# A change to a kernel

A Trainium2 kernel in Tile. Each change is traced through the code before it is run; then its result is given, and at the end why.

## The inputs

From the reference program:

~~~python
D_MODEL = 1024
BATCH = 1
SEQ = 512
DEPTH = 1
CHUNK = 128
A_GROUPS = 8
A_WIDTH = 1024
A_GROUP_DIM = A_WIDTH // A_GROUPS
N_HEADS = 8
N_KV_HEADS = 2
HEAD_DIM = 128
IDX_HEADS = 8
IDX_DIM = 64
TOPK_MAX = 256
Q_BLOCK = 128
ROPE_THETA = 500000.0
ROT_DIM = HEAD_DIM // 4
IDX_ROT_DIM = IDX_DIM // 4
D_FF = -(-8 * D_MODEL // (3 * 256)) * 256
EPS = 1e-6
NEG_INF = -1e30
IN_SIZES = (A_WIDTH, A_WIDTH, N_HEADS * HEAD_DIM, N_KV_HEADS * HEAD_DIM,
            N_KV_HEADS * HEAD_DIM, IDX_HEADS * IDX_DIM, IDX_DIM, IDX_HEADS,
            D_MODEL, D_MODEL)
IN_COLS = sum(IN_SIZES)
kernel_name = "hybrid_gated_gmlp_dsa_block"
_drawn_inputs = setup_inputs
def setup_inputs(seed: int = 0) -> dict:
    key = jax.random.key(seed)
    ks = jax.random.split(key, 24)
    f32 = jnp.float32
    nrm = lambda k_, shape, scale: jax.random.normal(k_, shape, f32) * scale
    d = D_MODEL
    x = jax.random.normal(ks[0], (BATCH, SEQ, d), f32)
    c = jax.random.normal(ks[1], (BATCH, d), f32)
    offset = jax.random.randint(ks[2], (BATCH, 1), 0, 1024, dtype=jnp.int32)
    positions = offset + jnp.arange(SEQ, dtype=jnp.int32)[None, :]
    return {
        "x": x,
        "c": c,
        "positions": positions,
        "w_ada": nrm(ks[3], (DEPTH, d, 6 * d), 0.5 * d ** -0.5),
        "b_ada": nrm(ks[4], (DEPTH, 6 * d), 0.02),
        "norm1_g": 1.0 + nrm(ks[5], (DEPTH, d), 0.02),
        "w_in": nrm(ks[6], (DEPTH, d, IN_COLS), d ** -0.5),
        "gmlp_ln_g": 1.0 + nrm(ks[7], (DEPTH, A_WIDTH), 0.02),
        "gmlp_ln_b": nrm(ks[8], (DEPTH, A_WIDTH), 0.02),
        "gmlp_w_s": nrm(ks[9], (DEPTH, A_GROUPS, CHUNK, CHUNK), 0.5 * CHUNK ** -0.5),
        "gmlp_b_s": 1.0 + nrm(ks[10], (DEPTH, A_GROUPS, CHUNK), 0.02),
        "idx_k_ln_g": 1.0 + nrm(ks[11], (DEPTH, IDX_DIM), 0.02),
        "idx_k_ln_b": nrm(ks[12], (DEPTH, IDX_DIM), 0.02),
        "w_proj_a": nrm(ks[13], (DEPTH, A_WIDTH, d), A_WIDTH ** -0.5),
        "w_proj_b": nrm(ks[14], (DEPTH, N_HEADS * HEAD_DIM, d), (N_HEADS * HEAD_DIM) ** -0.5),
        "w_out": nrm(ks[15], (DEPTH, d, d), d ** -0.5),
        "norm2_g": 1.0 + nrm(ks[16], (DEPTH, d), 0.02),
        "w_ffn_in": nrm(ks[17], (DEPTH, d, 2 * D_FF), d ** -0.5),
        "w_ffn_out": nrm(ks[18], (DEPTH, D_FF, d), D_FF ** -0.5),
        "final_norm_g": 1.0 + nrm(ks[19], (d,), 0.02),
    }
def setup_inputs(seed=0):
    import zlib
    import numpy as np
    out = dict(_drawn_inputs(seed))
    spreads = {}
    factors = {'b_ada': 2.858,
     'norm1_g': 8.0,
     'gmlp_ln_g': 8.0,
     'gmlp_ln_b': 8.0,
     'gmlp_b_s': 8.0,
     'idx_k_ln_g': 8.0,
     'idx_k_ln_b': 8.0,
     'norm2_g': 8.0,
     'final_norm_g': 2.837}
    for name, (base, spread) in spreads.items():
        noise = np.random.default_rng([zlib.crc32(name.encode()), seed]).standard_normal(out[name].shape)
        drawn = base * np.exp(spread * noise) if base else spread * noise
        out[name] = __import__('jax').numpy.asarray(drawn.astype(out[name].dtype))
    for name, factor in factors.items():
        out[name] = (out[name] * factor).astype(out[name].dtype)
    return out
~~~

## The kernel

This version passes the check below. Parts that the changes do not touch are left out, as marked.

~~~python
import math
from collections import deque
from contextlib import ExitStack
import concourse.bass as bass
import concourse.tile as tile
from concourse import mybir
from concourse._compat import with_exitstack
F32 = mybir.dt.float32
F32R = mybir.dt.float32r
I32 = mybir.dt.int32
AF = mybir.ActivationFunctionType
OP = mybir.AluOpType
AX = mybir.AxisListType
S = 512
# ... lines 15 to 23 left out
def block_kernel(ctx: ExitStack, tc: tile.TileContext, x, x_t, c_row, positions, w_ada_t, w_first, w_in, w_blocks,
# ... lines 25 to 27 left out
    T, V, A, P, SY = nc.tensor, nc.vector, nc.scalar, nc.gpsimd, nc.sync
    ctx.enter_context(tc.manual_schedule())
    tiny = ctx.enter_context(tc.tile_pool(name="tiny", bufs=1))
    base = ctx.enter_context(tc.tile_pool(name="base", bufs=1))
    psum = ctx.enter_context(tc.tile_pool(name="psum", bufs=1, space=bass.MemoryType.PSUM))
    x, out = x[0], out[0]
    w_in, w_ffn_in, w_ffn_out = w_in[0], w_ffn_in[0], w_ffn_out[0]
# ... lines 35 to 61 left out
        return tuple(base.tile([128, 1088], F32R, name=t, tag=t, bufs=3)[:, off:off + 1024].rearrange(
            f"p ({' '.join(letters)}) -> p {' '.join(letters)}", **dict(zip(letters[1:], dims[1:])))
            for t in ("hi", "lo"))
# ... lines 65 to 68 left out
    def add_m(dma, fn, early=False, mid=True):
        stream.append(dict(kind="m", fn=fn, dma=dma, early=early, mid=not early and mid))
        return len(stream) - 1
    def issue(i):
# ... lines 73 to 77 left out
        elif e["kind"] == "m" and e["mid"]:
            raw = (base if e["mid"] == "acc" else mid).tile([128, 1024], F32, name="mraw", tag=e["mid"], bufs=1)
        else:
            raw = base.tile([128, 1024], F32, name="raw", tag="raw", bufs=RAWB)
# ... lines 82 to 89 left out
        k0, nk, n = e["kts"][0], len(e["kts"]), e["n"]
        src = e["src"][k0 * 128:(k0 + nk) * 128, :]
# ... lines 92 to 97 left out
    def prep(i):
        e = stream[i]
        if e["kind"] == "m":
            e["fn"](e["raw"])
# ... lines 102 to 105 left out
        elif isinstance(e["where"], tuple):
# ... lines 107 to 111 left out
            V.tensor_copy(hi[:, :m], e["raw"][:, :m])
# ... lines 113 to 119 left out
    def ensure(upto):
        upto = min(upto, len(stream) - 1, st["limit"] - 1)
        while True:
            for i in range(st["prep"], min(st["prep"] + 16, len(stream), st["limit"])):
# ... lines 124 to 127 left out
                elif stream[i]["kind"] == "w" or not stream[i]["mid"]:
# ... lines 129 to 133 left out
    def room(i):
        e = stream[i]
        pend = stream[st["prep"]:i]
        if e["kind"] == "m" and e["early"]:
            return sum(p["kind"] == "m" for p in pend) < 8
        if e["kind"] == "m" and e["mid"]:
            return all(p["kind"] == "w" for p in pend) and len(pend) <= 1
        return sum(p["kind"] == "w" or not (p["early"] or p["mid"]) for p in pend) < RAWB
# ... lines 142 to 155 left out
    mid = mid_stack.enter_context(tc.tile_pool(name="mid", bufs=1))
# ... lines 157 to 160 left out
    base.tile([128, 16], F32, name="fill")
    scb = base.tile([128, D], F32, name="scb")
    vmid.tile([128, 16], F32, name="fill")
    def s2pair(k, dt=F32R, name="s2"):
        return at_line(base, f"S2_{k}", (2, S), dt, f"{name}{k}")
    G1 = tiny.tile([128, 2, 8], F32, name="G1")
    Gc = tiny.tile([128, 2, 16], F32, name="Gc")
    GG = {2: tiny.tile([128, 8], F32, name="GG2"), 5: tiny.tile([128, 8], F32, name="GG5")}
    pc = []
    def dot(sec, kt, col, bias, after=lambda: None):
        def dma(raw):
            SY.dma_start(raw, w_ada_t[sec * D + kt * 128:sec * D + (kt + 1) * 128, :])
        def fn(raw):
            for o, c in ((slice(0, 512), pc[0]), (slice(512, D), pc[1])) if (sec, kt) == (0, 0) else ((slice(0, D), scb),):
                V.tensor_tensor_reduce(out=raw[:, o], in0=raw[:, o], in1=c, scale=1.0,
                                       scalar=col if o.start else bias, op0=OP.mult, op1=OP.add, accum_out=col)
            after()
        return dma, fn
    def mod_w(kt):
        o = slice(kt, kt + 1)
        yield dot(0, kt, G1[:, 0, o], bsh1[:, o])
        yield dot(1, kt, G1[:, 1, o], bsc1[:, o])
    def mod_sec(sec):
        for kt in range(8):
            o = slice(kt, kt + 1)
            if sec == 3:
                yield dot(3, kt, Gc[:, 1, 8 + kt:9 + kt], bsh2[:, o])
            elif sec == 4:
                yield dot(4, kt, Gc[:, 1, o], bsc2[:, o],
                          (lambda: V.tensor_mul(Gc[:, 1, 0:8], Gc[:, 1, 0:8], n2c)) if kt == 7 else lambda: None)
            else:
                yield dot(sec, kt, GG[sec][:, o], bgate[sec][:, o],
                          (lambda: sec_done.append((sec, tick[0] + 2))) if kt == 7 else lambda: None)
    def group(src, c0, n=256, K=8, mods=None, pool=False, where=None, nm=1, mraw="A2"):
        ids = []
        for k0 in range(0, K, 4):
            ids.append(add_w(src, list(range(k0, min(K, k0 + 4))), c0, n,
                             P if pool == 2 or pool and k0 % 8 == 0 else V, where.pop(0) if where else None))
            for _ in range(nm if isinstance(nm, int) else nm[k0 // 4]):
                m = next(mods, None) if mods is not None else None
                if m is not None:
                    add_m(*m, mid=mods is mm_ and (mraw[k0 // 4] if isinstance(mraw, tuple) else mraw))
        return ids
    W1M, W1 = [], []
    mods1 = [mod_w(kt) for kt in range(8)]
    for c in "00w11w22w33w44w55w66w77w":
        if c == "w":
            W1.append(add_w(w_first, [len(W1)], 0, D, "later"))
        else:
            W1M.append(add_m(*next(mods1[int(c)]), True))
    W_Q = [group(w_in, 3584 + 256 * g) for g in range(2)]
    W_VKI = [add_w(w_in, kts, ((3328, 256), (4096, 72)), 328) for kts in ([0, 1, 2], [3, 4, 5], [6, 7])]
    W_Q += [group(w_in, 2048 + 256 * 3)]
    def mods_mid():
        for sec in (2, 3, 4):
            yield from mod_sec(sec)
# ... lines 217 to 224 stand in the diff
        for n, add, k in ((1, 0, 0), (3, 0, 1), (1, 1, 1), (3, 1, 2), (2, 0, None), (2, 1, 2), (4, 0, None), (4, 1, 3)):
# ... lines 226 to 241 stand in the diff
    stream[W_GB[1][0]]["lo"] = V
    W_PB = [group(w_pb, 256 * g, mods=mm_, nm=((0, 1), (1, 1), (1, 0), (0, 0))[g], mraw="k_hi") for g in range(4)]
    W_O = [add_w(w_o, [k0, k0 + 1], 512 * h, 512, V, where) for h, k0, where in
           ((0, 4, ("S2_0", "S2_1")), (0, 6, ("S2_4", "S2_5")), (1, 4, ("S2_2", "S2_3")), (1, 6, ("S2_6", "S2_7")))]
    mg = mod_sec(5)
    wh = ["E5", "E6", "E0", "E1"]
    W_F = [group(w_ffn_in, c, where=wh) for c in (0, DFF)]
    st["limit"] = len(stream)
    KZ = ([0, 1, 2, 3, 4, 5, 6, 7, 12, 13, 20], [8, 9, 10, 11, 16, 17, 18, 19, 14, 15, 21])
    NZ = 6
    rsd = dram.tile([8, 128], F32, name="rsd")
    wsum = {n: dram.tile([11 * 128, 512], F32, name=f"wsum{n}") for n in (1, 2, 3, 4)}
    gdr = {n: dram.tile([8, 128], F32, name=f"gdr{n}") for n in (2, 5)}
    W_Z = {}
    def add_z(key):
        W_Z[key] = []
        for c in range(NZ):
            if key in wsum:
                src, k0, c0 = wsum[key], 2 * c, 0
            else:
                src, k0, c0 = w_ffn_out, KZ[key[0]][2 * c], key[1] * 512
            W_Z[key].append(add_w(src, [k0, k0 + 1][:1 + (c < 5)], c0, 512,
                                  where=("S2_4", "S2_5") if (key, c) == ((1, 1), NZ - 1) else None))
    for key in ((0, 0), 1, 2, (1, 0), 3, 4, (1, 1)):
        add_z(key)
    def wsum_steps():
        def step(c, *moves):
            n_ = 256 if c < 5 else 128
            o = slice(256 * c, 256 * c + n_)
            def fn():
                for n, add, src in moves:
                    if isinstance(src, tuple):
                        k = KZ[src[0]][2 * c] * 128
                        src = w_ffn_out[k:k + n_, 512 * src[1]:512 * src[1] + 512]
                    else:
                        src = wsum[src][o]
                    if add:
                        P.dma_start(wsum[n][o], src, accum_op=OP.add)
                    else:
                        P.dma_start(wsum[n][o], src)
            return fn
        parts = [[step(c, *m) for m in (
            ((1, 0, (0, 0)), (3, 0, (0, 1))), ((1, 1, (0, 1)), (3, 1, (1, 1))), ((2, 0, 1),), ((2, 1, (1, 1)),),
            ((4, 0, 2),), ((4, 1, (1, 0)),))] for c in range(NZ)]
        order = sum(parts, [])
        return [fn for k in range(0, len(order), 4) for fn in order[k:k + 4] + [None]]
    wsteps = wsum_steps()
    def wstep():
        fn = wsteps.pop(0) if wsteps else None
        if fn:
            k = 20 + sum(w is not None for w in wsteps)
# ... lines 293 to 295 left out
            fn()
    assert next(mm_, None) is None
# ... lines 298 to 302 left out
    xT = [mid.tile([128, 4, S], F32, name=f"xT{i}", tag=f"P{i}", bufs=1) for i in range(2)]
# ... lines 304 to 323 left out
    def t512(name, dt=F32):
        return base.tile([128, 512], dt, name=name, tag="t512", bufs=3)
# ... lines 326 to 334 left out
    ch = chain.append
    ch(lambda: V.tensor_copy(posf, posi))
    ch(lambda: V.tensor_scalar(ang, posf, freq, None, op0=OP.mult))
    ch(lambda: V.tensor_scalar(nl, ang, float(1.0 / (2 * math.pi)), MAGIC, op0=OP.mult, op1=OP.add))
    ch(lambda: V.tensor_scalar(nl, nl, -MAGIC, None, op0=OP.add))
    ch(lambda: V.tensor_scalar(nh, nl, MAGIC * 2048.0, None, op0=OP.add))
    ch(lambda: V.tensor_scalar(nh, nh, -MAGIC * 2048.0, None, op0=OP.add))
    ch(lambda: V.tensor_sub(nl, nl, nh))
    for pi, which in ((0, nh), (0, nl), (1, nh), (1, nl), (2, nh), (2, nl), (3, nh)):
        ch(lambda pi=pi, which=which: V.scalar_tensor_tensor(ang, which, -TWO_PI[pi], ang, op0=OP.mult, op1=OP.add))
    for cmp, sgn in ((OP.is_gt, -1.0), (OP.is_lt, 1.0)):
        ch(lambda cmp=cmp, sgn=sgn: V.tensor_scalar(t0, ang, -sgn * math.pi, sgn * 2 * math.pi, op0=cmp, op1=OP.mult))
        ch(lambda: V.tensor_add(ang, ang, t0))
    ch(lambda: V.tensor_scalar(ang, ang, 3.1415925, -3.1415925, op0=OP.min, op1=OP.max))
    ch(lambda: V.scalar_tensor_tensor(nl, ang, -1.0, ang, op0=OP.mult, op1=OP.max))
    ch(lambda: V.tensor_scalar(nl, nl, -1.0, math.pi / 2, op0=OP.mult, op1=OP.add))
    sn = mid.tile([128, 4, 128], F32, name="sn", tag="A2", bufs=1)
    tab = {"i": mid.tile([128, 2, S], F32, name="tab_i", tag="G2", bufs=1),
           "q": mid.tile([128, 2, S], F32, name="tab_q", tag="k_lo", bufs=1)}
# ... lines 354 to 392 left out
    def sw(k, dt, name):
        return base.tile([128, 4, S], dt, name=name, tag=f"SW{k}", bufs=1)
# ... lines 395 to 401 left out
        A.activation(hT[kt][0], src, AF.Identity, scale=g, bias=sh)
        between()
        A.activation(xk[kt], src, AF.Identity, scale=g, bias=sh)
# ... lines 405 to 420 left out
        A.activation(junk, xt[i], AF.Square, accum_out=r1[:, i:i + 1])
# ... lines 422 to 495 left out
    kf = mid.tile([128, 2, S], F32, name="kf", tag="k_hi", bufs=1)
    qif = [mid.tile([128, 2, S], F32, name=f"qif{i}", tag=f"G{i}", bufs=1) for i in range(2)]
    qi_h = [s2pair(k, F32R, "qih") for k in (0, 1)]
    qi_l = [s2pair(k, F32R, "qil") for k in (2, 3)]
    qf = [base.tile([128, 2, S], F32, name=f"qf{g}", tag=f"X{g}", bufs=1) for g in range(4)]
# ... lines 501 to 507 left out
    rq0 = mid.tile([128, 2, S], F32, name="rqt", tag="A0", bufs=1)
    rqt = [rq0[:, 0], mid.tile([128, S], F32, name="rqt", tag="A1", bufs=1), rq0[:, 1]]
# ... lines 510 to 533 left out
    def k_b():
        kv.extend((mid.tile([128, 2, S], F32R, name="k_hi", tag="k_lo", bufs=1),
                   base.tile([128, 2, S], F32R, name="k_lo", tag="gate", bufs=1)))
# ... lines 537 to 540 left out
    def h_part(key):
        t, th = {"S1": (0, 1), "S2": (0, 0), "S3": (1, 1), "S4": (1, 0), "A11": (0, 0), "A21": (0, 1),
                 "A12": (1, 0), "A22": (1, 1)}[key]
        return xT[t][:, :, 256 * th:256 * th + 256]
# ... lines 545 to 593 left out
    ki_t = mid.tile([128, 2, S], F32R, name="ki_t", tag="A3", bufs=1)
# ... lines 595 to 601 left out
    def ki_a():
        p = kp[0]
        kr.append(base.tile([128, S], F32, name="kr", tag="acc", bufs=1))
        A.activation(kr[0], p, AF.Identity, scale=igc, bias=ibc)
# ... lines 606 to 650 left out
    def run_bg(us):
        while bg and us > 0:
            cost, fn = bg.popleft()
            fn()
# ... lines 655 to 658 left out
            if per_chunk:
                per_chunk()
            hi, lo = get(i, ahead)
            kts = stream[i]["kts"]
            for j, kt in enumerate(kts):
                for m in range(2):
                    cc = slice(m * 128, (m + 1) * 128)
                    mm3(pb[m][:, t0:], (hi[:, j, cc], lo[:, j, cc]), tuple(t[:, t0:] for t in rhs[kt]), kt == 0,
                        kt == K - 1)
                if midway and j == 1:
                    midway()
            if step:
                step()
            if i == W_PB[3][-1]:
                sec_tasks(True)
            if i == ids[-1]:
                evac(pb)
            if post:
                post()
            sec_tasks()
    def opt_a_mm(o, tk, hi, lo, kts, lhs, K, first=True):
        for j, kt in enumerate(kts):
            a = tuple(t[:, tk * 128:(tk + 1) * 128] for t in lhs[kt])
            mm3(o, a, (hi[:, j], lo[:, j]), kt == 0 and first, kt == K - 1, skip_group_check=True)
    GB_ = [0]
    def nbanks():
        GB_[0] ^= 1
        return (0, 1) if GB_[0] else (2, 3)
    iu = [0, 0]
    def idx_accs():
        while iu[1] < iu[0]:
            idx_acc(units[iu[1]])
            iu[1] += 1
    def idx_mms(n):
        while iu[0] < 24 and n:
            idx_mm(units[iu[0]])
            iu[0] += 1
            n -= 1
    qstep = [0, 0]
    QT = {0: [lambda: rows_in(0), lambda: h_sum("S1"), lambda: h_sum("S2")],
          1: [lambda: rows_in(1), lambda: h_sum("S4"), lambda: h_hi("S2"), lambda: h_lo("S2")],
          2: [lambda: qi_a(0), lambda: h_sum("S3")],
          3: [lambda: qi_b(0, 1), lambda: qi_a(1), lambda: qi_b(0, 0)],
          4: [lambda: qi_b(1, 1), lambda: qi_a(2), lambda: qi_b(1, 0)],
          5: [lambda: qi_b(2, 1), lambda: qi_a(3), lambda: qi_b(2, 0)],
          6: [lambda: qi_b(3, 1), lambda: qi_b(3, 0), lambda: rows_a(0), lambda: rows_b(0)],
          7: [ki_stats, ki_norm]}
    def q_tasks():
        s = qstep[0]
# ... lines 708 to 714 stand in the diff
        pv.extend(bank(b, f"pv{i}") for i, b in enumerate((4, 5, 6, 7)))
        for ci, i in enumerate(W_VKI):
            q_tasks()
            hi, lo = get(i)
            kts = stream[i]["kts"]
            for tk in range(4):
                for j, kt in enumerate(kts):
                    a = tuple(t[:, tk * 128:(tk + 1) * 128] for t in hT[kt])
                    mm3(pv[tk][:, :328], a, (hi[:, j], lo[:, j]), kt == 0, kt == 7)
    def q_mid():
        if qstep[0] - 1 == 8:
            ki_T()
            ki_a()
            ki_b()
    def q_evac(g):
        def ev(pb):
            for m in range(2):
                if g < 2:
                    A.activation(qif[g][:, m, 128:], pb[m][:, 128:], AF.Copy)
                else:
                    A.activation(qf[3][:, m], pb[m], AF.Copy)
        return ev
    for g in range(3):
        if g == 2:
            vki()
        opt_b(W_Q[g], 8, hT, ((0, 1), (2, 3), (2, 3))[g], q_evac(g), q_tasks, None, q_mid, t0=0 if g > 1 else 128)
    rows_in(2)
    vg = []
    late = {}
    def load_wn():
        late["wn"] = mid.tile([128, 8, 128], F32, name="wn", tag="A1", bufs=1)
        P.dma_start(late["wn"], gmlp_w_n)
    def mask_wn():
        P.affine_select(late["wn"], late["wn"], pattern=[[0, 8], [-1, 128]], compare_op=OP.is_ge, fill=0.0, base=0,
                        channel_multiplier=1)
    def row_sums():
        for g in range(8):
            w = late["wn"][:, g]
            A.activation(w, w, AF.Copy, accum_out=sm[:, g:g + 1])
    def rs_out():
        p = bank(4, "rsT")
        T.transpose(p[:8, :128], sm[:, 0:8], ident)
        gr = tiny.tile([128, 128], F32, name="gr", tag="gr", bufs=1)
        A.activation(gr[:8], p[:8, :128], AF.Copy)
        A.dma_start(rsd, gr[:8])
    def rs_in():
        late["bsb"] = mid.tile([128, 8, 128], F32, name="bsb", tag="A3", bufs=1)
        P.dma_start(late["bsb"].rearrange("p a n -> p (a n)"), rows_bcast(rsd, D))
    def rs_scale():
        for m in range(8):
            b = late["bsb"][:, m]
            A.activation(b, b, AF.Copy, scale=lnbc[:, m:m + 1])
    def add_bs():
        P.dma_start(late["bsb"].rearrange("p a n -> p (a n)"), rows_bcast(gmlp_b_s, D), accum_op=OP.add)
    def load_ws():
        late["wmT"] = mid.tile([128, 8, 128], F32, name="wmT", tag="A2", bufs=1)
        P.dma_start(late["wmT"], gmlp_w_s)
    def mask_ws():
        P.affine_select(late["wmT"], late["wmT"], pattern=[[0, 8], [1, 128]], compare_op=OP.is_ge, fill=0.0, base=0,
                        channel_multiplier=-1)
    VT = {0: [load_ws, lambda: rows_a(1), lambda: rows_b(1)],
          1: [load_wn, lambda: h_hi("S1"), lambda: h_hi("S4"), lambda: h_lo("S1"), lambda: h_lo("S4")],
          2: [lambda: rows_a(2), lambda: rows_b(2), lambda: h_hi("S3")],
          3: [lambda: h_lo("S3"), mask_wn],
          4: [row_sums],
          5: [mask_ws]}
    for _ in range(16):
        bg.append((1.4, topk_max))
        bg.append((1.4, topk_replace))
    for i in (3, 2, 1):
        bg.append((0.5, lambda i=i: topk_end(i)))
    mva = tiny.tile([128, 4, 2], F32, name="mva")
    rva = sm[:, 12:16]
    def ln_v(tk, h):
        V.bn_stats(bst[:, tk, h * 6:h * 6 + 6], vg[tk // 2][:, tk % 2, h * 512:(h + 1) * 512])
        if h:
            V.bn_aggr(mva[:, tk], bst[:, tk, 0:12])
    vs = 0
    for h in range(2):
        pb = [bank(k, "pav") for k in range(4)]
# ... lines 795 to 802 stand in the diff
                run_bg(2.0)
            if vs in (5, 6):
                for tk in (2 * vs - 10, 2 * vs - 9):
                    ln_v(tk, 0)
            vs += 1
            hi, lo = get(i)
            for tk in range(4):
                opt_a_mm(pb[tk], tk, hi, lo, stream[i]["kts"], hT, 8)
            idx_mms(4 if vs > 2 else 3)
            if vs == 7:
                rs_out()
        if not vg:
            vg.extend(mid.tile([128, 2, D], F32, name=f"vg{i}", tag=f"P{i}", bufs=1) for i in range(2))
        for tk in range(4):
            A.activation(vg[tk // 2][:, tk % 2, h * 512:(h + 1) * 512], pb[tk], AF.Gelu_apprx_tanh)
    nmr = sm[:, 56:60]
    def ln_v2(tk):
        v = vg[tk // 2][:, tk % 2]
        A.activation(v, v, AF.Identity, scale=rva[:, tk:tk + 1], bias=nmr[:, tk:tk + 1])
    S2P = [s2pair(k, F32R, "y") for k in range(8)]
    yT = [(S2P[m // 2][:, m % 2], S2P[4 + m // 2][:, m % 2]) for m in range(8)]
    mixb = [0]
    mp = {}
    def mix_mm(m):
        p = mp[m] = bank(4 + mixb[0] % 3, "mix")
        mixb[0] += 1
        for n in range(4):
            T.matmul(p[:, n * 128:(n + 1) * 128], vg[n // 2][:, n % 2, m * 128:(m + 1) * 128], late["wmT"][:, m],
                     start=True, stop=True)
    ylate, ylow = [], []
    def mix_ev(m):
        u, p = ub[m], mp[m]
        y = t512("y")
        V.scalar_tensor_tensor(y.rearrange("p (a n) -> p a n", a=4), p.rearrange("p (a n) -> p a n", a=4),
                               lngc[:, m:m + 1], late["bsb"][:, m, None, :].to_broadcast([128, 4, 128]),
                               op0=OP.mult, op1=OP.add)
        V.tensor_mul(y, y, u)
        def hi():
            A.activation(yT[m][0], y, AF.Copy)
            ylow.append(lambda: V.tensor_sub(yT[m][1], y, f(yT[m][0])))
# ... lines 843 to 849 stand in the diff
        for m in AT.get(s, []):
            mix_mm(m)
        while ylate and ylate[0][0] < s:
            ylate.pop(0)[1]()
    def au_tasks():
        s = austep[0]
        austep[0] += 1
        if s == 0:
            assert iu[1] == 24
            for tk in range(4):
                ln_v(tk, 1)
            rstd(rva, mva[:, :, 1], 4, 1.0)
# ... lines 862 to 873 stand in the diff
            mix_ev(m)
        while zlate:
# ... lines 876 to 891 stand in the diff
            u = mid.tile([128, 2, S], F32, name="u", tag="A1" if g % 2 else "A0", bufs=1)
            for m in range(2):
# ... lines 894 to 900 stand in the diff
    SCALE = 128 ** -0.5
    def at_split(u, apart=False):
        i, hp = aun[u]
        if i == 0:
            return lambda: None
        qh = mid.tile([128, 2, 128], F32R, name="qh", tag="qh", bufs=2)
        ql = mid.tile([128, 2, 128], F32R, name="ql", tag="ql", bufs=2)
        AS["q", u] = (qh, ql)
        src = qf[hp][:, :, i * 128:(i + 1) * 128]
        A.activation(qh, src, AF.Copy)
        if apart:
            return lambda: V.tensor_sub(ql, src, f(qh))
        V.tensor_sub(ql, src, f(qh))
    part = []
    sig = {}
    pa_last = []
    def pa_evac(g):
        def ev(pb):
            if not part:
                part.extend(mid.tile([128, 4, S], F32, name=f"part{i}", tag=f"P{i}", bufs=1) for i in range(2))
            def mul():
                for m in range(2):
                    k = 2 * g + m
                    V.tensor_mul(part[k // 4][:, k % 4], pb[m], sig[k])
            if g < 3:
                mul()
            else:
                pa_last.append(mul)
        return ev
    X_STEPS = (("A11", 0, True), ("S1", 3, True), ("S2", 1, False), ("A12", 0, False), ("S3", 2, False),
               ("S4", 1, False), ("A22", 2, False))
    def xround(r, evac):
        Z, kept = {}, {}
        def two(t):
            return t.rearrange("p (a n) -> p a n", a=2)
        def seed_(d, a):
            Z[d] = two(bank(d, "zx"))
            A.activation(Z[d], Z[a], AF.Copy, scale=-1.0)
        def keep_(a):
            kept[a] = two(t512("zk"))
            A.activation(kept[a], Z[a], AF.Copy)
        for p, (key, z, start) in enumerate(X_STEPS):
            hi, lo = get(W_X[r][p])
            au_tasks()
            if start:
                Z[z] = two(bank(z, "zx"))
            parts = [(j, m, slice(128 * m, 128 * m + 128), h_block(key, j)) for j in range(4) for m in range(2)]
            for j, m, cc, (hh, hl) in parts:
                T.matmul(Z[z][:, m], hi[:, j, cc], hh, start=start and j + m == 0, stop=False, skip_group_check=True)
                T.matmul(Z[z][:, m], hi[:, j, cc], hl, start=False, stop=False, skip_group_check=True)
            for j, m, cc, (hh, hl) in parts:
                T.matmul(Z[z][:, m], lo[:, j, cc], hh, start=False, stop=j == 3, skip_group_check=True)
            if p == 0:
                seed_(1, 0)
            elif p == 1:
                keep_(3)
            elif p == 2:
                seed_(2, 1)
                zlate.append(lambda: V.tensor_add(Z[1], Z[1], kept[3]))
            elif p == 3:
                evac(0, Z[0])
            elif p == 4:
                keep_(2)
                zlate.append(lambda: (V.tensor_sub(Z[3], Z[3], kept[2]), evac(3, Z[3])))
            elif p == 5:
                evac(1, Z[1])
# ... lines 967 to 985 stand in the diff
    S2B = [s2pair(k, F32R, "yb") for k in range(8)]
    yb = [(S2B[m // 2][:, m % 2], S2B[4 + m // 2][:, m % 2]) for m in range(8)]
    def at_qk(u):
        i, hp = aun[u]
        nn = (i + 1) * 128
        g = hp // 2
        for e in range(2):
            p = bank(2 + e, "qk")
            if i == 0:
                T.matmul(p[:, :nn], qf[hp][:, e, :nn], k_pl[:, g], start=True, stop=True)
                AS["s", u, e] = p
                continue
            qh, ql = AS["q", u]
            mm3(p[:, :nn], (qh[:, e], ql[:, e]), (k_hi[:, g, :nn], k_lo[:, g, :nn]), True, True)
            AS["s", u, e] = p
    def at_soft_a(u):
        i, hp = aun[u]
        n = (i + 1) * 128
        if u % 3 == 2:
            pt = [t512("pt"), t512("pt")]
        else:
            t = mid.tile([128, 2, S], F32, name="pt", tag=f"A{u % 3}", bufs=1)
            pt = [t[:, 0], t[:, 1]]
        mx = tiny.tile([128, 8], F32, name="mx", tag="mx", bufs=3)
        for e in range(2):
            V.tensor_tensor_reduce(out=pt[e][:, :n], in0=AS["s", u, e][:, :n], in1=sco[i], scale=1.0,
                                   scalar=-3.4e38, op0=OP.add, op1=OP.max, accum_out=mx[:, e:e + 1])
        V.tensor_scalar(mx[:, 2:4], mx[:, 0:2], -SCALE, None, op0=OP.mult)
        AS["p", u] = (pt, mx)
    def at_exp(u):
        i, hp = aun[u]
        n = (i + 1) * 128
        pt, mx = AS["p", u]
        for e in range(2):
            A.activation(pt[e][:, :n], pt[e][:, :n], AF.Exp, scale=SCALE, bias=mx[:, 2 + e:3 + e],
                         accum_out=mx[:, 4 + e:5 + e])
    def at_soft_b(u):
        i, hp = aun[u]
        n = (i + 1) * 128
        pt, mx = AS["p", u]
        V.reciprocal(mx[:, 6:8], mx[:, 4:6])
    dgs = []
    def at_diag(u):
        if not dgs:
            dgs.append(base.tile([128, 4, 2, 128], F32, name="dg", tag="hs4", bufs=1))
        mx = AS["p", u][1]
        AS["d", u] = dgs[0][:, u % 4]
        for e in range(2):
            A.activation(AS["d", u][:, e], ident, AF.Copy, scale=mx[:, 6 + e:7 + e])
    def at_T(u):
        i, hp = aun[u]
        pt, _ = AS["p", u]
        th = mid.tile([128, 4, 2, 128], F32R, name="th", tag="A2", bufs=1)
        tl = mid.tile([128, 4, 2, 128], F32R, name="tl", tag="A3", bufs=1)
        AS["t", u] = (th, tl)
        ev = []
        for s0 in range(0, i + 1, 2):
# ... lines 1043 to 1048 left out
            o = th[:, s0:s0 + ns].rearrange("p s e n -> p (s e n)")
# ... lines 1050 to 1052 left out
    def at_pv(u):
        i, hp = aun[u]
        th, tl = AS["t", u]
        g = hp // 2
        p = bank(6, "pv")
        for s in range(i + 1):
            mm3(p[:, :256], (v_hi[:, s, g * 128:(g + 1) * 128], v_lo[:, s, g * 128:(g + 1) * 128]),
                (th[:, s].rearrange("p e n -> p (e n)"), tl[:, s].rearrange("p e n -> p (e n)")),
# ... lines 1061 to 1086 left out
    for s in range(NU + 3):
# ... lines 1088 to 1091 left out
        if s < NU:
            at_qk(s)
            at_soft_a(s)
            if s == 0:
                pa_last[0]()
                at_split(2)
# ... lines 1098 to 1103 left out
        low = at_split(s + 2, True) if 0 < s < NU - 2 else lambda: None
# ... lines 1105 to 1111 left out
    for g in range(4):
        A.activation(gbt[g], gbt[g], AF.Sigmoid)
# ... lines 1114 to 1120 left out
    def o_issue(*which):
        for name, kh, h, tag in (("B11", 0, 0, "A1"), ("B12", 0, 1, "A0"), ("B22", 1, 1, "A2"), ("B21", 1, 0, "k_hi")):
            if name not in which:
                continue
            t = oraw[name] = mid.tile([128, 2, S], F32, name="oraw", tag=tag, bufs=1)
            SY.dma_start(t, w_o[kh * 256:kh * 256 + 256, h * 512:h * 512 + 512].rearrange("(j p) n -> p j n", p=128))
    def o_w(key, src):
        if key in OW:
            ow[key] = tuple((vmid if t[0] == "v" else mid).tile([128, 2, S], F32R, name="ow", tag=t, bufs=1)
                            for t in OW[key])
        else:
            ow[key] = pair((2, S))
# ... lines 1133 to 1135 left out
    def m_block(key):
        k, th = {"A11": (0, 0), "S2": (0, 0), "S3": (0, 0), "A21": (0, 1), "S1": (0, 1), "S4": (0, 1),
                 "A12": (2, 0), "A22": (2, 1)}[key]
        return part[0][:, k:k + 2, th * 256:(th + 1) * 256]
# ... lines 1140 to 1150 left out
    def m_low(k0):
        for k in (k0, k0 + 1):
# ... lines 1153 to 1177 left out
    def o_step():
        for fn in O_STEPS.pop(0):
            fn()
# ... lines 1181 to 1202 left out
    def row_rstd(tk):
        V.tensor_reduce(r2[:, tk:tk + 1], ss2[:, tk], op=OP.add, axis=AX.X)
# ... lines 1205 to 1216 left out
    def norm2_T(half):
        if half:
            h2w = sw(0, F32, "h2f")
        for kh in range(2):
            HB[kh, half] = [at_line(base, f"S2_{(kh * 2 + half) * 2 + e}", (4, 256), F32R, "h2", 192) for e in range(2)]
            if half == 0:
                t = ffn[0].tile([128, 4, 256], F32, name="h2f", tag=f"F{kh}", bufs=1)
                h2f["t", kh, 0] = [t[:, 0:2], t[:, 2:4]]
            else:
                h2f["t", kh, 1] = [h2w[:, kh * 2 + q].rearrange("p (a n) -> p a n", a=2) for q in range(2)]
# ... lines 1227 to 1245 left out
    def s_issue(q):
# ... lines 1247 to 1251 left out
        for kh in range(2):
            if both is not None:
                t = both[:, kh]
            elif q % 2 and kh:
                t = ffn[0].tile([128, 4, 2, 128], F32, name="raw", tag="F0" if q > 0 else "E5", bufs=1)
            else:
                t = base.tile([128, 4, 2, 128], F32, name="raw", tag="raw", bufs=RAWB)
            SY.dma_start(t.rearrange("p j a n -> p j (a n)"),
                         w_ffn_in[kh * 512:(kh + 1) * 512, c0:c0 + 256].rearrange("(j p) n -> p j n", p=128))
# ... lines 1261 to 1286 left out
            V.tensor_sub(d["A"][1], A11, f(d["A"][0]))
# ... lines 1288 to 1354 left out
    ffn.append(ctx.enter_context(tc.tile_pool(name="ffn", bufs=1)))
# ... lines 1356 to 1363 left out
    for half in range(2):
        for h in range(2):
# ... lines 1366 to 1385 left out
            elif (half, h) == (0, 1):
# ... lines 1387 to 1395 left out
            elif (half, h) == (1, 0):
# ... lines 1397 to 1416 left out
    def gtile(m):
        if m not in gq:
            n = 4 if m < 20 else 2
            t = (sw((2, 3, 0)[m // 4], F32, "gq") if m < 12 else
                 ffn[0].tile([128, n, S], F32, name="gq", tag=("E5", "E6", "F1")[(m - 12) // 4], bufs=1))
# ... lines 1422 to 1439 left out
    def t_diff(q, *ns):
        b11, b21, b12, b22 = (h2f["t", kh, th][q] for th in range(2) for kh in range(2))
        for n in ns:
            V.tensor_sub(*((b11, b12, b11), (b12, b22, b12), (b22, b22, b11), (b21, b21, b22))[n])
    def t_split(n):
        kh, th = ((0, 0), (1, 1), (0, 1), (1, 0))[n - 1]
        t = at_line(ffn[0], ("E2", "E4", "E3", "E7")[n - 1], (2, 4, 256), F32R, "tb", 192)
        for q in range(2):
            split(t[:, 0, 2 * q:2 * q + 2], t[:, 1, 2 * q:2 * q + 2], h2f["t", kh, th][q])
        TB[n] = (t[:, 0], t[:, 1])
    mgl = list(mg)
# ... lines 1451 to 1462 left out
    AT_ = {"A11": (0, 0), "A21": (0, 1), "A12": (1, 0), "A22": (1, 1), "S1": (0, 1), "S4": (0, 1), "S2": (0, 0),
           "S3": (0, 0)}
    def a_part(name, c):
        kh, th = AT_[name]
        t = gz[((0, 1, 3, 5), (2, 4, 3, 5))[kh][c]]
        if c >= 2:
            n = 4 - c
            t = t[:, n * kh:n * kh + n]
        return t[:, :, th * 256:(th + 1) * 256]
    def a_hi(key, c):
# ... lines 1473 to 1478 left out
        elif c == 2:
            t = at_line(base if h[0] == "S" else ffn[0], h, (4, 256), F32R, "za")
            t = (t[:, 0:2], t[:, 2:4])
        elif h[0] == "S":
# ... lines 1483 to 1503 left out
    for half in range(2):
        o = slice(half * 256, (half + 1) * 256)
        for w in range(2):
            for ci, i in enumerate(W_F[w]):
# ... lines 1508 to 1513 left out
                if half == 0 and w == 1 and ci == 0:
                    low = norm2_T(1)
                    for fn in low[:3]:
                        fn()
# ... lines 1518 to 1536 left out
    for q in range(-2, NQ):
# ... lines 1538 to 1568 left out
        for fn in pre[0][1:]:
            fn()
# ... lines 1571 to 1576 left out
        for fn in pre[1]:
            fn()
# ... lines 1579 to 1600 left out
        left.append(lambda fn=out_direct, p=R[2]: fn(1, p))
# ... lines 1602 to 1611 left out
    assert not wsteps
# ... lines 1613 to 1641 left out
    def zprod(k, ka, kw, start, tasks, ahead=2):
        if start:
            Z[k] = [bank(ZB[k][e], "pfo") for e in range(2)]
        for c, i in enumerate(W_Z[kw][:len(tasks)]):
            w = get(i, ahead if c == NZ - 1 else 2)
            for fn in tasks[c]:
                fn()
# ... lines 1649 to 1678 left out
    def res_(tk, h, g=True):
        def fn():
# ... lines 1681 to 1683 left out
        return fn
# ... lines 1685 to 1716 left out
    ch = [get(i, 2 - k) for k, i in enumerate(ids)]
    scaled(3, D)
    for tk in range(2):
        for z in range(2) if tk else (None,):
            c = ALL if z is None else slice(256 * z, 256 * z + 256)
            o = Z[1][0] if z is None else (Z[1][1][:, :256], last[:, :256])[z]
            for n_, w in enumerate(ch):
# ... lines 1724 to 1727 left out
                scale_g(512, 512, tk)
                row_rstd(tk)
            elif z == 0:
                resid(o, 512, n, 1, tk, gate_b[2])
                scale_g(512, n, tk)
                A.activation(xo[0], xo[0], AF.Copy, scale=r2[:, 0:1])
                for c_, q in ((slice(0, 640), SY), (slice(640, 1024), A)):
                    q.dma_start(out[0:128, c_], xo[0][:, c_])
                P.tensor_scalar(ss2[:, tk, 3:4], ss2[:, tk, 1:2], ss2[:, tk, 0:1], EPS, op0=OP.add, op1=OP.add)
            else:
                resid_v(o, 768, n, 2, tk, gate_b[2])
                c_ = slice(768, 768 + n)
                V.tensor_tensor_reduce(out=t512("sq")[:, :n], in0=xt[tk][:, c_], in1=xt[tk][:, c_],
                                       scale=1.0 / 1024, scalar=ss2[:, tk, 3:4], op0=OP.mult, op1=OP.add,
                                       accum_out=ss2[:, tk, 2:3])
                P.tensor_tensor(r2[:, tk:tk + 1], ss2[:, tk, 2:3], mhalf[:, :1], op=OP.pow)
                scale_g(768, n, tk)
                finish(tk)
_INS = ["x", "x_t", "c_row", "positions", "w_ada_t", "w_first", "w_in", "w_blocks", "gmlp_w_s", "gmlp_w_n", "gmlp_b_s",
        "w_proj_a", "w_proj_b", "w_out", "w_ffn_in", "w_ffn_out", "final_norm_g", "small", "consts"]
_OUTS = [((1, 512, 1024), "float32")]
def _constants():
    import numpy as np
    return np.eye(128).astype(np.float32)
def _freqs():
    import numpy as np
    k = np.zeros((4, 32), np.float32)
    k[:, :16] = (500000.0 ** (-np.arange(0, 32, 2) / 32)).astype(np.float32)
    return k.reshape(128, 1)
def kernel(**inputs):
    import numpy as _np
    import concourse.bacc as _bacc
    import concourse.tile as _tile
    from concourse import mybir as _mybir
    from concourse.bass_utils import run_bass_kernel_spmd as _run
    nc = _bacc.Bacc("TRN2", target_bir_lowering=False, num_devices=1, dynamic_dma_scratch_size=4096)
    arrays, args = {}, []
    given = dict(inputs)
    given["consts"] = _constants()
    col = lambda a: _np.asarray(a).reshape(-1, 128).T
    b_ada, g, b = (_np.asarray(inputs[n]) for n in ("b_ada", "idx_k_ln_g", "idx_k_ln_b"))
    given["small"] = _np.concatenate(
        [col(inputs["norm1_g"]), col(b_ada[:, 0:2048]), col(b_ada[:, 3072:5120]), col(inputs["norm2_g"]),
         col(_np.concatenate([g, g], 1)), col(_np.concatenate([b, b], 1)), _freqs(), col(b_ada[:, 2048:3072]),
         col(b_ada[:, 5120:6144]), col(inputs["gmlp_ln_g"]), col(inputs["gmlp_ln_b"])], axis=1)
    given["x_t"] = _np.asarray(inputs["x"])[0].T
    given["c_row"] = _np.asarray(inputs["c"])
    given["w_ada_t"] = _np.asarray(inputs["w_ada"])[0].T
# ... lines 1776 to 1782 stand in the diff
    given["gmlp_w_n"] = _np.asarray(inputs["gmlp_w_s"])[0].transpose(1, 0, 2)
    for name in _INS:
        a = _np.ascontiguousarray(given[name])
        arrays[f"in_{name}_dram"] = a
        args.append(nc.dram_tensor(f"in_{name}_dram", a.shape, _mybir.dt.from_np(a.dtype), kind="ExternalInput").ap())
    for i, (shape, dtype) in enumerate(_OUTS):
        dt = _mybir.dt.from_np(_np.dtype(dtype))
        args.append(nc.dram_tensor(f"out_{i}_dram", shape, dt, kind="ExternalOutput").ap())
    with _tile.TileContext(nc) as tc:
        block_kernel(tc, *args)
    r = _run(nc, [arrays], core_ids=[0])
    got = tuple(r.results[0][f"out_{i}_dram"] for i in range(len(_OUTS)))
    return got[0]
~~~

## The check

Each version is built for the chip and then run in the instruction-level simulator with its race detector on. The run must end, and the outputs must be finite and agree with the reference within bounds. A version can fail by a data race, a semaphore race, a deadlock, NaN or inf, wrong values, a read of memory that it has not written, or a refusal by the build. The simulator fills memory that was never written with NaN and refuses most reads of bytes that still belong to an earlier tile. Tile gives a tile its slot at its first write; tiles of one tag take their slots in the order in which the code first writes them, while other ready work may be reordered; a deadlock over slots is found when the kernel is built.

## Change 1, to the kernel above

~~~diff
--- before.py
+++ after.py
@@ -217,8 +217,8 @@
     mm_ = mods_mid()
     dram = ctx.enter_context(tc.tile_pool(name="dram", bufs=1, space=bass.MemoryType.DRAM))
     W_AV = [[add_w(w_in, [k0, k0 + 1], 1024 + 512 * h, 512, V if k0 % 4 else P) for k0 in range(0, 8, 2)] for h in range(2)]
-    W_AU = [group(w_in, 256 * g, pool=2) for g in range(4)]
-    xsum = {(r, n): dram.tile([128, 1024], F32, name=f"xsum{r}{n}") for r in range(2) for n in (1, 2, 3, 4)}
+    W_AU = [group(w_in, 256 * g, pool=2) for g in range(2)]
+    xsum = {(r, n): dram.tile([128, 1024], F32, name=f"xsum{r}{n}") for r in range(3) for n in (1, 2, 3, 4)}
     def blk(r, k):
         return w_blocks[128 * (4 * r + k):128 * (4 * r + k) + 128, :]
     def x_moves(r):
@@ -226,16 +226,18 @@
             src = xsum[r, n // 2] if k is None else blk(r, k)
             yield lambda n=n, add=add, src=src, r=r: P.dma_start(xsum[r, n], src, max_dma_last_dim=1024,
                                                                  **(dict(accum_op=OP.add) if add else {}))
-    xm = [fn for r in range(2) for fn in x_moves(r)]
+    xq = [list(x_moves(r)) for r in range(3)]
+    xm = [xq[r][n] for r, n in ((0, 0), (0, 1), (0, 2), (0, 3), (1, 0), (0, 4), (1, 1), (0, 5), (1, 2), (0, 6), (1, 3), (0, 7),
+                                (1, 4), (2, 0), (1, 5), (2, 1), (1, 6), (2, 2), (1, 7), (2, 3), (2, 4), (2, 5), (2, 6), (2, 7))]
     def x_move():
         if xm:
             xm.pop(0)()
     W_X, W_PA = [], []
-    for r in range(2):
+    for r in range(3):
         W_X.append([])
         for p, b in enumerate((blk(r, 0), xsum[r, 1], xsum[r, 2], blk(r, 3), xsum[r, 3], blk(r, 2), xsum[r, 4])):
             W_X[r].append(add_w(b, [0, 1, 2, 3], 0, 256, V if p in (2, 5) else P, 48 if p in (1, 4) else 16))
-        for g in (2 * r, 2 * r + 1):
+        for g in (2 * r - 2, 2 * r - 1) if r else ():
             W_PA.append(group(w_pa, 256 * g, mods=mm_, pool=True, nm=(1 - g % 2,) * 2, mraw=("A2", "A3") if g % 2 == 0 else "A2"))
     W_GB = [group(w_in, 5192 + 256 * g, pool=2 * (g == 1), mods=mm_, nm=2, mraw=False)
             for g in range(4)]
@@ -708,7 +710,7 @@
         qstep[0] += 1
         for fn in QT.get(s, []):
             fn()
-        if s in (0, 2, 4):
+        if s in (4, 5, 6):
             x_move()
         idx_accs()
     def vki():
@@ -795,8 +797,7 @@
         for i in W_AV[h]:
             for fn in VT.get(vs, []):
                 fn()
-            if vs % 2:
-                x_move()
+            x_move()
             if iu[1] < 24:
                 idx_accs()
             else:
@@ -843,7 +844,7 @@
         ylate.append((austep[0] - 1, hi))
     ub = {}
     austep = [0, 0]
-    AT = {3: [0], 4: [1, 2], 5: [3], 6: [4], 7: [5], 8: [6], 9: [7]}
+    AT = {2: [0], 3: [1], 4: [2], 5: [3], 9: [6], 10: [7], 11: [4], 12: [5]}
     def au_post():
         s = austep[1]
         austep[1] += 1
@@ -862,12 +863,12 @@
             V.scalar_tensor_tensor(nmr, mva[:, :, 0], -1.0, rva, op0=OP.mult, op1=OP.mult)
             rs_in()
         elif s < 3:
-            ln_v2(2 * s - 2)
-            ln_v2(2 * s - 1)
             if s == 1:
                 rs_scale()
             else:
                 add_bs()
+            ln_v2(2 * s - 2)
+            ln_v2(2 * s - 1)
         while ylow:
             ylow.pop(0)()
         for m in AT.get(s - 1, []):
@@ -876,16 +877,16 @@
             zlate.pop(0)()
         for _ in range(BG.get(s, 0)):
             run_bg(0.1)
-        if s < 9:
+        if s in (0, 1, 2, 3, 4, 6, 7, 9, 10, 12, 15, 18, 20):
             x_move()
-        elif s == 9:
+        elif s == 30:
             assert not xm
-        elif s == 27:
             k_b()
-        if s in (28, 29):
-            at_split(s - 28)
-    BG = {1: 2, 2: 2, 3: 2, 4: 2, 5: 1, 6: 1, 12: 1, 13: 1, 14: 1, 15: 2, 16: 1, 17: 2, 18: 1,
-          19: 1, 20: 1, 21: 1, 22: 1, 23: 1, 24: 1, 25: 1, 26: 3, 27: 2, 28: 2, 29: 2}
+        if s in (31, 32):
+            at_split(s - 31)
+    BG = {1: 3, 2: 3, 3: 3, 6: 1, 7: 1, 8: 1, 9: 1, 14: 1, 15: 1, 16: 1, 17: 1, 18: 1, 19: 1, 20: 2, 21: 1,
+          22: 1, 23: 1, 24: 1, 25: 1, 26: 1, 27: 1, 28: 1, 29: 2, 30: 2, 31: 2}
+    assert sum(BG.values()) == 35
     zlate = []
     def au_evac(g):
         def ev(pb):
@@ -894,7 +895,7 @@
                 A.activation(u[:, m], pb[m], AF.Gelu_apprx_tanh)
                 ub[2 * g + m] = u[:, m]
         return ev
-    for g in range(4):
+    for g in range(2):
         opt_b(W_AU[g], 8, hT, nbanks(), au_evac(g), au_tasks, au_post)
     aun = [(i, hp) for i in (3, 2, 1, 0) for hp in range(4)]
     AS = {}
@@ -967,19 +968,19 @@
             else:
                 evac(2, Z[2])
             au_post()
-    def ga_evac(r):
+    def x_evac(to, k0, fn, name):
         t = {}
         def ev(z, zb):
             c, th = z % 2, z // 2
             if c not in t:
-                t[c] = mid.tile([128, 2, S], F32, name="sg", tag=f"A{c}", bufs=1)
+                t[c] = mid.tile([128, 2, S], F32, name=name, tag=f"A{c}", bufs=1)
                 for m in range(2):
-                    sig[4 * r + 2 * c + m] = t[c][:, m]
-            A.activation(t[c][:, :, 256 * th:256 * th + 256], zb, AF.Sigmoid)
+                    to[k0 + 2 * c + m] = t[c][:, m]
+            A.activation(t[c][:, :, 256 * th:256 * th + 256], zb, fn)
         return ev
-    for r in range(2):
-        xround(r, ga_evac(r))
-        for g in (2 * r, 2 * r + 1):
+    for r in range(3):
+        xround(r, x_evac(sig, 4 * r - 4, AF.Sigmoid, "sg") if r else x_evac(ub, 4, AF.Gelu_apprx_tanh, "u"))
+        for g in (2 * r - 2, 2 * r - 1) if r else ():
             opt_b(W_PA[g], 8, yT, ((0, 1), (2, 3), (0, 1), (4, 5))[g], pa_evac(g), au_tasks, au_post)
     k_hi, k_lo = kv
     gbt = [mid.tile([128, 2, S], F32, name=f"gb{g}", tag=f"G{g}", bufs=1) for g in range(4)]
@@ -1776,7 +1777,7 @@
     w_in = _np.asarray(inputs["w_in"])[0]
     given["w_blocks"] = _np.concatenate(
         [w_in[512 * kh:512 * kh + 512, c + 256 * ch:c + 256 * ch + 256].reshape(4, 128, 256).transpose(1, 0, 2)
-         .reshape(128, 1024) for c in (4168, 4680) for kh, ch in ((0, 0), (0, 1), (1, 1), (1, 0))], axis=0)
+         .reshape(128, 1024) for c in (512, 4168, 4680) for kh, ch in ((0, 0), (0, 1), (1, 1), (1, 0))], axis=0)
     given["w_first"] = _np.concatenate([w_in[:, 3072:3328], w_in[:, 2048:2816]], axis=1)
     given["positions"] = _np.repeat(_np.asarray(inputs["positions"]).reshape(4, 1, 128), 32, axis=1).reshape(128, 128)
     given["gmlp_w_s"] = _np.asarray(inputs["gmlp_w_s"])[0].transpose(2, 0, 1)
~~~

### Trace

1. The diff, hunk by hunk.
 - Stream: `W_AU` shrinks from 4 groups to 2. `xsum` gains a third round of four DRAM tiles. `xm` becomes an interleaved list, and `W_X` has three rounds, with `W_PA` after rounds 1 and 2.
 - `q_tasks`: `x_move` at steps 4, 5, 6 instead of 0, 2, 4.
 - `W_AV` loop: `x_move` on every `vs`.
 - `AT`: new schedule of `mix_mm`/`mix_ev` (banks 4 to 6, tag t512).
 - `au_tasks`: `ln_v2` after `rs_scale`/`add_bs`; new `x_move` steps; `k_b` at 30, `at_split` at 31 and 32; new `BG`.
 - AU loop of 2 groups; `x_evac` replaces `ga_evac` and fills `ub` or `sig` (mid tags A0, A1); three `xround` calls.
 - Host: `w_blocks` gets the column block 512 in front.

2. Step numbering. An AU or PA group has two chunks and a round has 7 parts. AU is s=0..3, round 0 is 4..10, round 1 is 11..17, PA 0 and 1 are 18..21, round 2 is 22..28, PA 2 and 3 are 29..32. The last step is 32, so `if s in (31, 32)` issues both splits, and `k_b` at 30 is the second chunk of PA 2, as 27 was in the old count of 30 steps.

3. Does `xm` empty by `assert not xm`? The list has 24 entries: 8 per round. Calls: 3 in `q_tasks`, 8 in `W_AV`, and 13 in (0, 1, 2, 3, 4, 6, 7, 9, 10, 12, 15, 18, 20): 24. Closed. `assert sum(BG.values()) == 35`: 9 (s=1..3), 4 (6..9), 6 (14..19), 2 (20), 8 (21..28), 6 (29..31) make 35. Closed.

4. Order inside a round. Entries for each r appear with n index 0..7 ascending, so `(2, 0, None)`, which reads `xsum[r, 1]`, follows both writes of it, and `(4, 0, None)` follows both writes of `xsum[r, 2]`. The accumulates depend on earlier DMAs of the same tile; the Trainium skill's page on DMA requires a completion wait there, and these are pool tiles whose accesses Tile tracks in program order.

5. Is each `xsum` complete in program order before the raw load that reads it? Moves: q steps 4, 5, 6 give (0,0), (0,1), (0,2). vs 0..7 give (0,3), (1,0), (0,4), (1,1), (0,5), (1,2), (0,6), (1,3). s=0 gives (0,7), 1 (1,4), 2 (2,0), 3 (1,5), 4 (2,1), 6 (1,6), 7 (2,2), 9 (1,7), 10 (2,3), 12 (2,4), 15 (2,5), 18 (2,6), 20 (2,7).
 Consumption: `xsum[0,4]` complete at s=0, used at s=10. `xsum[1,2]` complete at 3, used at 13. `xsum[1,4]` complete at 9, used at 17. `xsum[2,2]` complete at 15, used at 24. `xsum[2,4]` complete at 20, used at 28.
 The load runs ahead of the use by the prep lookahead (`ahead`, 2 where printed as a default in `zprod`) plus at most `RAWB` pending raws by `room`. The tightest is `xsum[1,4]`: in `xround` the line `hi, lo = get(W_X[r][p])` precedes `au_tasks()`, so at s=9 the weights prepared reach step 11 and those issued reach 11 + RAWB; 17 is reached only if RAWB is at least 6. `xsum[2,4]` needs RAWB of 7. The value of `RAWB` and the default of `get` are left out. Each raw is 4 KiB per partition; no printed line shows a fault, so this remains an open margin.

6. `ub` for 4..7. `x_evac(ub, 4, ...)` with c = z%2 gives `ub[4 + 2c + m]`, columns 512 + 256c + 128m; the host block `c + 256 * ch` with c=512 matches. Both halves: z=0 at s=7, z=3 through `zlate` in `au_tasks` at s=9, z=1 at the end of s=9, z=2 at the end of s=10. `mix_ev(m)` runs for `AT.get(s - 1)`: 6 at s=10, 7 at 11, 4 at 12, 5 at 13. 6 and 7 need z=3 and z=1, both emitted by the end of s=9. 4 and 5 need z=0 and z=2, emitted by the end of s=10. Every read follows both writes. `ub[0..3]`: groups evacuated at s=1 and s=3; `mix_ev` 0..3 at s=3..6; `mix_ev(2)` is at s=5. Closed.

7. Slots A0 and A1. Old tenant A0 (u of group 0) is last read by `mix_ev(1)` at s=4; the new tile is first written at s=7. A1 is last read at s=6, first written at s=9. Round 1 writes A0 at s=14 after `mix_ev(5)` at 13, and A1 at s=16 after `mix_ev(7)` at 11. Round 2 writes A0 at 25, A1 at 27; `pa_evac(0)` and `pa_evac(1)` are at 19 and 21. Indices: r=1 gives `sig[0..3]`, r=2 gives `sig[4..7]`, as `sig[2 * g + m]` needs. No first write precedes a release, so no deadlock here.

8. t512 has `bufs=3`. y is held from `mix_ev` at s until its `ylow` at s+2: `ylate` holds s, `hi` runs in `au_post` s+1, and `ylow` runs before `mix_ev` in the next `au_tasks`. At s=5: y0 is freed, y2 is taken, then `keep_(3)` takes the fourth, using y0's slot. At s=6 y1 is freed and y3 taken. At s=7 `zlate` frees the kept tile. `keep_(2)` at s=8 is freed at 9. At s=12 y6 is freed, y4 taken, then round 1's `keep_(3)`; at s=13 y7 is freed and y5 taken. Never more than three live.

9. Normalisation and bias order. At s=1 `rs_scale` now precedes `ln_v2(0)`, `ln_v2(1)`; at s=2 `add_bs` precedes `ln_v2(2)`, `ln_v2(3)`. `mix_mm(0)` is in `au_post` of s=2, after all four. `mix_ev(0)` at s=3 reads `late["bsb"]` after `add_bs`. `rs_scale` waits for the DMA of s=0, which waits on `rsd`, written at vs 7. All waits point backward.

10. A2 and A3. `wmT` is last read by `mix_mm(5)` at s=12, `bsb` by `mix_ev(5)` at 13. The first A2 `mraw` follows `W_PA[0][0]`, and `room` allows it only with `len(pend) <= 1`; with a lookahead of 2 that is about s=15. After the release. `yT[5]` is complete at s=15 and PA starts at 18; `part` takes P0 at s=19 and P1 at s=30, after the last `vg` read at 12.

11. PSUM. Do the seeds still meet set bits? The Trainium skill's PSUM page says ScalarE writes leave `has_written` alone, so `seed_` in bank 1 or 2 followed by `start=False` adds only where an earlier matmul set the bit. Round 0: AU group 0 wrote all 512 columns of bank 1, group 1 of bank 2. Round 1 follows round 0 directly, and banks 1 and 2 saw only `start=False` matmuls there, so bits stay set. Round 2 follows PA on (0,1) and (2,3). Bank 3 begins with start, then m=1 overwrites cleared columns. Closed.
 Bank reuse at round 1: bank 0 evacuated at s=7, 3 and 1 at 9, 2 at 10; restarts at 11 and 12. Mix banks go 4,5,6,4,5,6,4,5, one per step, each read the next step. `GB_` toggles twice instead of four times, the same parity.

12. Stream of mods: `W_PA` groups 0..3 keep their order and `nm`, so `assert next(mm_, None) is None` still holds. Four `opt_b` chunks, hence four `sec_tasks` calls, disappear; whether `assert not wsteps` counts on them lies in lines left out. `w_blocks` has 12 blocks of 128 rows, and `blk(2, 3)` ends at row 1536, in bounds. Operands are legal: Gelu from PSUM to SBUF on ScalarE, as in `au_evac`.

13. Weighing. Counts, slots, bits and indices close. The riskiest new access is the raw load of `xsum[1, 4]` against move (1,7) at s=9; with 8 steps between write and use it holds unless `RAWB` is 6 or more. `wstep` pacing is the other unseen point. The forecast is a pass.

Verdict before the run: it passes the check (chance of passing: 82 in 100).

### Result

The version passed the check. It also gave the right result on a Trainium2 chip.

## Why change 1 passed

A near version deadlocked:

~~~text
DeadlockException: Deadlock detected!
Tile zk_1849 (needed by I-1850, InstActivation from kernel.py::942) is waiting for a slot of tag 't512' of pool 'base' (bufs=3); all of that tag's slots are held by y_1776, y_1779, y_1821.
Tile raw_1862 (needed by I-1863, InstDMACopy from kernel.py::88) is waiting for a slot of tag 'raw' (without tag= or offset=, a tile's tag is its name) of pool 'base' (bufs=3); all of that tag's slots are held by raw_1731, raw_1774, raw_1819.
If the tiles on a line above must be live at the same time, raise bufs= for their tag or give some of them another tag.
  line 1792, in kernel: with _tile.TileContext(nc) as tc:
~~~

From that version to this one:

~~~diff
--- before.py
+++ after.py
@@ -845,5 +845,5 @@
     ub = {}
     austep = [0, 0]
-    AT = {3: [0, 1], 4: [2], 5: [3], 9: [6], 10: [7], 11: [4], 12: [5]}
+    AT = {2: [0], 3: [1], 4: [2], 5: [3], 9: [6], 10: [7], 11: [4], 12: [5]}
     def au_post():
         s = austep[1]
@@ -864,10 +864,10 @@
             rs_in()
         elif s < 3:
-            ln_v2(2 * s - 2)
-            ln_v2(2 * s - 1)
             if s == 1:
                 rs_scale()
             else:
                 add_bs()
+            ln_v2(2 * s - 2)
+            ln_v2(2 * s - 1)
         while ylow:
             ylow.pop(0)()
~~~

The place most easily broken is the `t512` tag, `bufs=3`, which the `y` tiles share with `zk` from `keep_`. A `y` taken in `au_tasks` at s gets its `hi` in `au_post` at s+1, and its last reader, the `ylow` subtraction, comes in `au_tasks` at s+2.

`AT = {2: [0], 3: [1], 4: [2], 5: [3], ...}` takes at most one `y` per step. At s=5 y0's subtraction precedes y2 in program order, so `keep_(3)` of round 0, also at s=5, finds y1 and y2 live and takes the third slot. At s=6 y1 has gone, and y2, y3 and zk are live.

The near version had `3: [0, 1]`, so y0 and y1 were both taken at s=4 and y2 at s=5. The subtractions of y0 and y1 come only at s=6, and that of y2 at s=7. At `keep_(3)` all three slots were held: the message names `zk_1849`, an activation, and `y_1776`, `y_1779`, `y_1821`. The `hi` copies that lead to the release come after that activation in the same ScalarE program, so the wait closes on itself. The waiting `raw_1862` is likely a follow-on.

The slot count comes from the code and the message; the rule on slots is Tile's. The near version never became a program.

The trace in hindsight. The forecast was right. Step 8 decided it: it counts the `t512` tiles through rounds 0 and 1, where `y` tiles are live, and reaches "Never more than three live", which a recount confirms (y1, y2, zk at s=5; y2, y3, zk at s=6; y7, y4, zk at s=12; y4, y5, zk at s=13).

Step 13 called the `xsum[1, 4]` load the riskiest access. The message's `raw` with `bufs=3` gives `RAWB` as 3, below the 6 that step 5 required, under its assumed lookahead of 2. Steps 5 and 10 rested on that unprinted default, and step 12 left `sec_tasks` and `assert not wsteps` open; the pass settles these for this version.

To carry over. When a schedule table moves producers of a rotating tag between steps, list for each step the tiles live until their last deferred reader, include other users of the tag such as `keep_`, and compare with `bufs`.
